# A change to a kernel

A Trainium2 kernel in Tile for eight cores. Each change is traced through the code before it is run; then its result is given, and at the end why.

## The inputs

From the reference program:

~~~python
D_MODEL = 1024
BATCH = 1
SEQ = 1024
DEPTH = 1
GRID_W = 64
CTX_LEN = 256
D_POOL = 1024
POOL_GROUPS = 4
POOL_WINDOWS = (2, 4, 8, 16)
POOL_GW = D_POOL // POOL_GROUPS
D_LRU = 1024
LRU_BLOCKS = 8
LRU_BW = D_LRU // LRU_BLOCKS
LRU_CONV_W = 4
LRU_C = 8.0
D_FF = 3 * D_MODEL
FFN_CONV_W = 3
N_MOD = 6
EPS = 1e-6
D_IN = D_POOL + 2 * D_LRU + 2 * D_MODEL
SPLITS = (D_POOL, D_POOL + D_LRU, D_POOL + 2 * D_LRU, D_POOL + 2 * D_LRU + D_MODEL)
kernel_name = 'hybrid_pool_rglru_convffn_dit_block'
_drawn_inputs = setup_float32
def setup_float32(seed: int = 0) -> dict:
    key = jax.random.key(0)
    ks = jax.random.split(key, 32)
    f32 = jnp.float32
    def nrm(k, shape, scale):
        return jax.random.normal(k, shape, f32) * scale
    p_lam = jax.random.uniform(ks[19], (DEPTH, 2, D_LRU), f32, 0.9, 0.999)
    return {
        'x': nrm(ks[0], (BATCH, SEQ, D_MODEL), 1.0),
        'c': nrm(ks[1], (BATCH, D_MODEL), 1.0),
        'ctx': nrm(ks[2], (BATCH, CTX_LEN, D_MODEL), 1.0),
        'c_ctx': nrm(ks[3], (D_MODEL,), 1.0),
        'w_mod': nrm(ks[4], (DEPTH, D_MODEL, N_MOD * D_MODEL), D_MODEL ** -0.5),
        'b_mod': nrm(ks[5], (DEPTH, N_MOD * D_MODEL), 0.01),
        'g_pre_mix': 1.0 + nrm(ks[6], (DEPTH, D_MODEL), 0.05),
        'g_post_mix': 1.0 + nrm(ks[7], (DEPTH, D_MODEL), 0.05),
        'g_pre_ffn': 1.0 + nrm(ks[8], (DEPTH, D_MODEL), 0.05),
        'g_post_ffn': 1.0 + nrm(ks[9], (DEPTH, D_MODEL), 0.05),
        'w_in': nrm(ks[10], (DEPTH, D_MODEL, D_IN), D_MODEL ** -0.5),
        'pool_w': nrm(ks[11], (DEPTH, POOL_GROUPS, POOL_GW, POOL_GW), POOL_GW ** -0.5),
        'pool_scale': 1.0 + nrm(ks[12], (DEPTH, D_POOL), 0.1),
        'lru_conv_w': nrm(ks[13], (DEPTH, LRU_CONV_W, D_LRU), LRU_CONV_W ** -0.5),
        'lru_conv_b': nrm(ks[14], (DEPTH, D_LRU), 0.01),
        'lru_wa': nrm(ks[15], (DEPTH, 2, LRU_BLOCKS, LRU_BW, LRU_BW), LRU_BW ** -0.5),
        'lru_ba': nrm(ks[16], (DEPTH, 2, D_LRU), 0.01),
        'lru_wx': nrm(ks[17], (DEPTH, 2, LRU_BLOCKS, LRU_BW, LRU_BW), LRU_BW ** -0.5),
        'lru_bx': nrm(ks[18], (DEPTH, 2, D_LRU), 0.01),
        'lru_lambda': jnp.log(p_lam) - jnp.log1p(-p_lam),
        'w_proj_pool': nrm(ks[20], (DEPTH, D_POOL, D_MODEL), D_POOL ** -0.5),
        'w_proj_lru': nrm(ks[21], (DEPTH, D_LRU, D_MODEL), D_LRU ** -0.5),
        'w_out': nrm(ks[22], (DEPTH, D_MODEL, D_MODEL), D_MODEL ** -0.5),
        'w_up': nrm(ks[23], (DEPTH, D_MODEL, 2 * D_FF), D_MODEL ** -0.5),
        'ffn_conv_w': nrm(ks[24], (DEPTH, FFN_CONV_W, FFN_CONV_W, 1, D_FF), 1.0 / FFN_CONV_W),
        'ffn_conv_b': nrm(ks[25], (DEPTH, D_FF), 0.01),
        'w_down': nrm(ks[26], (DEPTH, D_FF, D_MODEL), D_FF ** -0.5),
    }
def setup_float32(seed=0):
    import zlib
    import numpy as np
    out = dict(_drawn_inputs(seed))
    spreads = {}
    factors = {'ctx': 22.851,
     'b_mod': 3.164,
     'lru_conv_b': 6.088,
     'lru_ba': 64.0,
     'lru_bx': 39.628,
     'ffn_conv_b': 8.0}
    for name, (base, spread) in spreads.items():
        noise = np.random.default_rng([zlib.crc32(name.encode()), seed]).standard_normal(out[name].shape)
        drawn = base * np.exp(spread * noise) if base else spread * noise
        out[name] = __import__('jax').numpy.asarray(drawn.astype(out[name].dtype))
    for name, factor in factors.items():
        out[name] = (out[name] * factor).astype(out[name].dtype)
    return out
def setup_inputs():
    return {k: jnp.asarray(v).astype(jnp.bfloat16) for k, v in setup_float32(0).items()}
~~~

## The kernel

This version passes the check below. Parts that the changes do not touch are left out, as marked.

~~~python
import numpy as np
import ml_dtypes
import concourse.bass as bass
from concourse import mybir
from concourse.replica_groups import logical_to_physical_core_id, get_dma_mask_from_physical, CoreAddress
BF = mybir.dt.bfloat16
F32 = mybir.dt.float32
AF = mybir.ActivationFunctionType
OP = mybir.AluOpType
ET = mybir.EngineType
GROUPS = [list(range(8))]
ALL = ("core_a", "core_b", "hbm")
def input_shard_spec():
    return {
        "x": (None, ALL, None),
        "ctx": (None, ALL, None),
        "lru_conv_w": (None, None, ALL),
        "lru_conv_b": (None, ALL),
        "lru_wa": (None, None, ALL, None, None),
        "lru_wx": (None, None, ALL, None, None),
        "lru_ba": (None, None, ALL),
        "lru_bx": (None, None, ALL),
# ... lines 23 to 26 left out
def pool_factors():
    facs = []
    for w in (2, 4, 8, 16):
        def one(n):
            pos = np.arange(n)
            lo = np.clip(pos - w // 2, 0, n)
            hi = np.clip(pos + w - w // 2, 0, n)
            j = np.arange(n)
            m = ((j[None] >= lo[:, None]) & (j[None] < hi[:, None])).astype(np.float64)
            return m / (hi - lo)[:, None]
        r, c = one(16), one(64)
        p = np.arange(128)
        rr = np.stack([r[:, 2 * t + p // 64].T for t in range(8)], axis=1)
        cc = c[:, p % 64].T
        facs.append(np.concatenate([rr.reshape(128, 128), cc], axis=1))
    return np.stack(facs).astype(np.float32)
class Arena:
    def __init__(self, pool):
        self.pool, self.taken = pool, []
    def __call__(self, name, shape, dtype, first, last):
        size = int(np.prod(shape[1:])) * (4 if dtype == F32 else 2)
        size = (size + 31) // 32 * 32
        at = 0
        live = sorted((o, o + s) for o, s, f, l in self.taken if not (l < first or f > last))
        for lo, hi in live:
            if at + size <= lo:
                break
            at = max(at, hi)
        self.taken.append((at, size, first, last))
        return self.pool.tile(shape, dtype, name=name, offset=at)
    def top(self):
        return max(o + s for o, s, _, _ in self.taken)
def kernel(tc, ins, outs):
# ... lines 60 to 64 left out
    with tc.sbuf_pool(name="small", bufs=1) as sm, tc.sbuf_pool(name="arena", bufs=1) as big, \
            tc.psum_pool(name="psum", bufs=1) as pp, \
            tc.manual_schedule():
        A = Arena(big)
        uid = [0]
        def P(bank, dtype=F32, banks=1):
            uid[0] += 1
            n = banks * (512 if dtype == F32 else 1024)
            return pp.tile([128, n], dtype, name=f"ps{uid[0]}", offset=bank * 2048)
        def small(name, shape, dtype=F32):
            return sm.tile(shape, dtype, name=name)
        def after(inst, on):
            tc.add_manual_dep(inst.ins, on.ins.name, mybir.DependencyInfo(mybir.DependencyClass.Sync, mybir.DependencyReason.DATA),
                              reason="keep the DMA queues free for the exchange")
            return inst
        zeros = small("zeros", [128, 512], BF)
        nc.vector.memset(zeros[:], 0.0)
        ccol = small("ccol", [128, 16], BF)
        xown = small("xown", [128, 1024], BF)
        cown = small("cown", [32, 1024], BF)
        ident2 = small("ident2", [128, 2, 128], BF)
        ident, nident = ident2[:, 0, :], ident2[:, 1, :]
        nc.gpsimd.dma_start(out=xown[:], in_=ins["x"][0])
        nc.sync.dma_start(out=cown[:], in_=ins["ctx"][0])
        with nc.allow_non_contiguous_dma("two vectors of 1024 as columns"):
            nc.sync.dma_start(out=ccol[:, 0:8], in_=ins["c"][0].rearrange("(k p) -> p k", p=128))
            nc.sync.dma_start(out=ccol[:, 8:16], in_=ins["c_ctx"][:].rearrange("(k p) -> p k", p=128))
        nc.sync.dma_start(out=ident2[:], in_=ident_d[:, :, :].rearrange("a p c -> p a c"))
        pid = nc.sync.partition_id()
        wmod1 = A("wmod1", [128, 8, 256], BF, 0, 0)
        w_mod_v = ins["w_mod"][0].rearrange("(k p) c -> p k c", p=128)
        nc.sync.dma_start(out=wmod1[:], in_=w_mod_v[:, :, bass.ds(pid * 256, 256)])
        st_a = small("st_a", [21, 128], BF)
        st_b = small("st_b", [66, 128], BF)
        rows = {}
        nrow = {0: 0, 1: 0}
        def vrow(eng, which, key, ap, n):
            at = nrow[which]
            rows[key] = (which, at)
            eng.dma_start(out=(st_a, st_b)[which][at:at + n, :], in_=ap)
            nrow[which] += n
        vrow(nc.sync, 0, "b_mod1", ins["b_mod"][0, bass.ds(pid * 256, 256)].rearrange("(k p) -> k p", p=128), 2)
        vrow(nc.gpsimd, 0, "g_pre_mix", ins["g_pre_mix"][0].rearrange("(k p) -> k p", p=128), 8)
        vrow(nc.gpsimd, 0, "lam", ins["lru_lambda"][0], 2)
        vrow(nc.gpsimd, 0, "conv_w", ins["lru_conv_w"][0], 4)
        vrow(nc.gpsimd, 0, "conv_b", ins["lru_conv_b"][:, :], 1)
        vrow(nc.gpsimd, 0, "ba", ins["lru_ba"][0], 2)
        vrow(nc.gpsimd, 0, "bx", ins["lru_bx"][0], 2)
        win = [A(f"win{b}", [128, 8, 128], BF, 0, 2) for b in range(3)]
        wing = A("wing", [128, 8, 256], BF, 0, 2)
        w_in_v = ins["w_in"][0].rearrange("(k p) c -> p k c", p=128)
        def load_win(b):
            return nc.sync.dma_start(out=win[b][:], in_=w_in_v[:, :, bass.ds(pid * 128 + b * 1024, 128)])
        fac = small("fac", [128, 192])
        nc.sync.dma_start(out=fac[:], in_=fac_d[bass.ds(pid // 2, 1), :, :].rearrange("g p f -> (g p) f"))
        load_win(1)
        wa = small("wa", [128, 2, 128], BF)
        wx = small("wx", [128, 2, 128], BF)
        nc.sync.dma_start(out=wa[:], in_=ins["lru_wa"][0].rearrange("s o c d -> c (s o) d"))
        nc.sync.dma_start(out=wx[:], in_=ins["lru_wx"][0].rearrange("s o c d -> c (s o) d"))
        eps = small("eps", [128, 1])
        nc.vector.memset(eps[:], 1e-6)
        dummy = small("dummy", [128, 1])
        nc.scalar.activation(dummy[:], eps[:], AF.Tanh)
        def warm(n, bank):
            p = P(bank)
            for _ in range(n):
                nc.tensor.matmul(p[:], lhsT=zeros[:, 0:128], rhs=zeros[:], start=True, stop=True)
        warm(11, 7)
        vca = small("vca", [128, 21])
        vcb = small("vcb", [128, 66])
        def col(key, i=0, n=1):
            which, o = rows[key]
            return (vca, vcb)[which][:, o + i:o + i + n]
        ssq = small("ssq", [128, 2])
        junk = small("junk", [128, 1024], BF)
        junka = small("junka", [128, 1024], BF)
        rstd = small("rstd", [128, 2])
        sendh = [A(f"sendh{i}", [128, 2, 160], BF, 0, 2) for i in range(4)]
        nc.scalar.activation(junka[0:32, :], cown[:], AF.Square, accum_out=ssq[0:32, 1:2])
        cth = small("cth", [128, 16])
        nc.scalar.activation(cth[:], ccol[:], AF.Tanh, scale=0.5)
        csil = small("csil", [128, 16])
        csb = small("csb", [128, 2, 8], BF)
        nc.vector.scalar_tensor_tensor(csil[:], cth[:], 1.0, ccol[:], OP.add, OP.mult)
        nc.vector.tensor_scalar(csb[:].rearrange("p a k -> p (a k)"), csil[:], 0.5, None, OP.mult)
        nc.scalar.activation(dummy[:], eps[:], AF.Sqrt)
        nc.vector.scalar_tensor_tensor(junk[:], xown[:], 1.0, xown[:], OP.mult, OP.mult, accum_out=ssq[:, 0:1])
        nc.scalar.activation(rstd[:, 0:1], ssq[:, 0:1], AF.Sqrt, scale=1.0 / 1024, bias=eps[:])
        nc.scalar.activation(rstd[0:32, 1:2], ssq[0:32, 1:2], AF.Sqrt, scale=1.0 / 1024, bias=eps[0:32, :])
        dgx = small("dgx", [128, 128], BF)
        dgc = small("dgc", [32, 32], BF)
        nc.vector.reciprocal(rstd[:, 0:1], rstd[:, 0:1])
        nc.vector.tensor_scalar(dgx[:], ident, rstd[:, 0:1], None, OP.mult)
        nc.vector.reciprocal(rstd[0:32, 1:2], rstd[0:32, 1:2])
        nc.vector.tensor_scalar(dgc[:], ident2[0:32, 0, 0:32], rstd[0:32, 1:2], None, OP.mult)
        ptv = [P(3 + i)[:, 0:320].rearrange("p (k t) -> p k t", k=2) for i in range(4)]
        for k in range(8):
            nc.tensor.matmul(ptv[k // 2][:, k % 2, 0:128], lhsT=xown[:, k * 128:(k + 1) * 128], rhs=dgx[:], start=True, stop=True)
        for k in range(8):
            nc.tensor.matmul(ptv[k // 2][:, k % 2, 128:160], lhsT=cown[:, k * 128:(k + 1) * 128], rhs=dgc[:], start=True, stop=True)
        pva = P(1, BF)
        nc.tensor.transpose(pva[:, 0:21], st_a[:], ident[0:21, 0:21])
        pm = P(2)
        for b in range(2):
            for k in range(8):
                nc.tensor.matmul(pm[:, 2 * b:2 * b + 2], lhsT=wmod1[:, k, b * 128:(b + 1) * 128], rhs=csb[:, :, k],
                                 start=k == 0, stop=k == 7)
        warm(13, 7)
        nc.vector.tensor_copy(sendh[0][:], ptv[0])
        nc.scalar.copy(sendh[1][:], ptv[1])
        nc.vector.tensor_copy(vca[:], pva[:, 0:21])
        modl1 = small("modl1", [128, 2, 2])
        nc.vector.tensor_tensor(modl1[:], pm[:, 0:4].rearrange("p (b j) -> p b j", j=2),
                                col("b_mod1", 0, 2).unsqueeze(2).to_broadcast([128, 2, 2]), OP.add)
        nc.vector.tensor_copy(sendh[2][:], ptv[2])
        nc.scalar.copy(sendh[3][:], ptv[3])
        nssq = small("nssq", [128, 1])
        ssqe = small("ssqe", [128, 1])
        nc.vector.tensor_scalar(nssq[:], ssq[:, 0:1], -1.0, None, OP.mult)
        nc.vector.scalar_tensor_tensor(ssqe[:], ssq[:, 0:1], 1.0 / 1024, eps[:], OP.mult, OP.add)
        moda1 = small("moda1", [128, 8, 4])
        hK = ((0, 2), (2, 2), (4, 2), (6, 2))
        hA = [A(f"hA{i}", [128, 8, n, 160], BF, 0, 2) for i, (_, n) in enumerate(hK)]
        def hk(k):
            return hA[k // 2][:, :, k % 2, :]
        upc = A("upc", [128, 259], BF, 1, 2)
        upx = A("upx", [128, 1027], BF, 1, 2)
        pmat = A("pmat", [128, 8, 16, 64], BF, 0, 1)
        def make_pmat(eng, t):
            eng.tensor_tensor(pmat[:, t], fac[:, 128:192].unsqueeze(1).to_broadcast([128, 16, 64]),
                              fac[:, t * 16:(t + 1) * 16].unsqueeze(2).to_broadcast([128, 16, 64]), OP.mult)
        with tc.collective(replica_groups=GROUPS, shared_outs=[moda1[:]] + [h[:] for h in hA], sems=5) as cc:
            inc_m = cc.remote_dma_broadcast_einops(moda1[:], modl1[:].rearrange("p b j -> p (b j)"), remote_sem=cc.sems[4], repeat="R p f -> S p R f")
            for i, (k0, n) in enumerate(hK):
                inc = cc.remote_dma_broadcast_einops(hA[i][:].rearrange("p r k t -> p r (k t)"),
                                                     sendh[i][:].rearrange("p k t -> p (k t)"),
                                                     remote_sem=cc.sems[i], repeat="R p f -> S p R f")
            cc.wait_inc(cc.sems[4], inc_m, acquire=[moda1[:]])
            nc.gpsimd.memset(upc[:, 0:2], 0.0)
            nc.gpsimd.memset(upc[:, 258:259], 0.0)
            nc.gpsimd.memset(upx[:, 0:2], 0.0)
            nc.gpsimd.memset(upx[:, 1026:1027], 0.0)
            cc.wait_inc(cc.sems[0], inc, acquire=[hA[0][:]])
            make_pmat(nc.gpsimd, 6)
            for i in range(1, 4):
                cc.wait_inc(cc.sems[i], inc, acquire=[hA[i][:]])
        mod1 = moda1[:].rearrange("p r (b j) -> p (r b) j", j=2)
        lam = col("lam", 0, 2)
        nlam = small("nlam", [128, 2])
        nc.vector.tensor_scalar(nlam[:], lam, -1.0, None, OP.mult)
        alam = small("alam", [128, 2])
        nc.vector.tensor_tensor(alam[:], lam, nlam[:], OP.max)
        elam = small("elam", [128, 2])
        nc.scalar.activation(elam[:], alam[:], AF.Exp, scale=-1.0)
        llam = small("llam", [128, 2])
        nc.scalar.activation(llam[:], elam[:], AF.Ln, bias=1.0)
        nc.scalar.activation(dummy[:], eps[:], AF.Tanh)
        hba = small("hba", [128, 4])
        nc.vector.tensor_scalar(hba[:], col("ba", 0, 4), 0.5, None, OP.mult)
        cdiag = small("cdiag", [128, 4, 128], BF)
        for k in range(4):
            nc.vector.tensor_scalar(cdiag[:, k, :], ident, col("conv_w", k), None, OP.mult)
        make_pmat(nc.vector, 0)
        sc_x = small("sc_x", [128, 8])
        sc_c = small("sc_c", [128, 8])
        nc.vector.scalar_tensor_tensor(sc_x[:], mod1[:, 8:16, 0], 1.0, col("g_pre_mix", 0, 8), OP.add, OP.mult)
        nc.vector.scalar_tensor_tensor(sc_c[:], mod1[:, 8:16, 1], 1.0, col("g_pre_mix", 0, 8), OP.add, OP.mult)
        shb = small("shb", [128, 8, 2], BF)
        held = nc.vector.tensor_copy(shb[:], mod1[:, 0:8, :])
        def bc(v):
            return v.unsqueeze(2).to_broadcast([128, 8, 128])
        w1x = A("w1x", [128, 8, 128], BF, 0, 2)
        w1c = A("w1c", [128, 8, 128], BF, 0, 2)
        nc.vector.tensor_tensor(w1x[:], win[1][:], bc(sc_x[:]), OP.mult)
        nc.vector.tensor_tensor(w1c[:], win[1][:], bc(sc_c[:]), OP.mult)
        pb = P(2)
        for k in range(8):
            nc.tensor.matmul(pb[:, 0:2], lhsT=win[1][:, k, :], rhs=shb[:, k, :], start=k == 0, stop=k == 7)
        b1 = small("b1", [128, 2])
        nc.vector.tensor_copy(b1[:], pb[:, 0:2])
        spl = small("spl", [128, 2])
        nc.vector.scalar_tensor_tensor(spl[:], nlam[:], 0.0, llam[:], OP.max, OP.add)
        cs = small("cs", [128, 2])
        nc.vector.tensor_scalar(cs[:], spl[:], -4.0, None, OP.mult)
        ncs = small("ncs", [128, 2])
        nc.vector.tensor_scalar(ncs[:], spl[:], 4.0, None, OP.mult)
        for t in range(1, 4):
            make_pmat(nc.vector, t)
        after(load_win(0), held)
        nc.sync.dma_start(out=wing[:], in_=w_in_v[:, :, bass.ds(pid * 256 + 3072, 256)])
        load_win(2)
        vrow(nc.sync, 1, "b_mod2", ins["b_mod"][0, bass.ds(pid * 512 + 2048, 512)].rearrange("(k p) -> k p", p=128), 4)
        chain = []
        def paced(tile, src, n, lag=3):
            step = tile.shape[1] // n
            for q in range(n):
                d = nc.sync.dma_start(out=tile[:, q * step:(q + 1) * step], in_=src[:, q * step:(q + 1) * step])
                if len(chain) >= lag:
                    after(d, chain[-lag])
                chain.append(d)
        pw = A("pw", [128, 4, 2, 256], BF, 0, 3)
        paced(pw, ins["pool_w"][0].rearrange("g (i c) d -> c g i d", c=128), 1)
        wpp = A("wpp", [128, 8, 1024], BF, 0, 3)
        wpl = A("wpl", [128, 8, 1024], BF, 0, 3)
        for w, key in ((wpp, "w_proj_pool"), (wpl, "w_proj_lru")):
            paced(w, ins[key][0].rearrange("(k p) c -> p k c", p=128), 4)
        def hx(k, half):
            return hk(k)[:, half * 4:half * 4 + 4, 0:128]
        pu = [P(5), P(6), P(7)]
        for k in range(8):
            for half in range(2):
                nc.tensor.matmul(pu[1 + half][:], lhsT=w1x[:, k, :], rhs=hx(k, half), start=k == 0, stop=k == 7)
            nc.tensor.matmul(pu[0][:, :256], lhsT=w1c[:, k, :], rhs=hk(k)[:, :, 128:160], start=k == 0, stop=k == 7)
        nc.scalar.activation(upx[:, 2:514], pu[1][:], AF.Identity, bias=b1[:, 0:1])
        nc.vector.tensor_scalar(upx[:, 514:1026], pu[2][:], b1[:, 0:1], None, OP.add)
        nc.vector.tensor_scalar(upc[:, 2:258], pu[0][:, :256], b1[:, 1:2], None, OP.add)
        xc = A("xc", [128, 1536], BF, 1, 2)
        pcv = [P(0), P(1), P(2)]
        for p, o, n, src in ((pcv[2], 768, 512, lambda k: upx[:, 512 + k:1024 + k]), (pcv[1], 256, 512, lambda k: upx[:, k:k + 512]),
                             (pcv[0], 0, 256, lambda k: upc[:, k:k + 256])):
            for k in range(4):
                nc.tensor.matmul(p[:, :n], lhsT=cdiag[:, k, :], rhs=src(k), start=k == 0, stop=k == 3)
            if o == 256:
                nc.scalar.activation(xc[:, o:o + n], p[:, :n], AF.Identity, bias=col("conv_b"))
            else:
                nc.vector.tensor_scalar(xc[:, o:o + n], p[:, :n], col("conv_b"), None, OP.add)
        nc.gpsimd.tensor_tensor(win[0][:], win[0][:], bc(sc_x[:]), OP.mult)
        nc.gpsimd.tensor_copy(xc[:, 1280:1536], xc[:, 0:256])
        pup = [P(7), P(6)]
        def u_pool(tt):
            t = tt % 4
            for k in range(8):
                nc.tensor.matmul(pup[tt // 4][:, t * 128:(t + 1) * 128], lhsT=hk(k)[:, tt, 0:128],
                                 rhs=win[0][:, k, :], start=k == 0, stop=k == 7)
        u_pool(0)
# ... lines 301 to 309 left out
        def gate(w, d, bank):
            p = P(bank, banks=3)
            if d == 0:
                parts = ((256, 0, 256), (512, 256, 512), (1024, 768, 512))
                view = p[:, 256:1536]
            else:
                parts = ((0, 256, 512), (512, 768, 512), (1024, 0, 256))
                view = p[:, 0:1280]
            for po, xo, n in parts:
                nc.tensor.matmul(p[:, po:po + n], lhsT=w[:, d, :], rhs=xc[:, xo:xo + n], start=True, stop=True)
            return view
        xcd = (xc[:, 0:1280], xc[:, 256:1536])
        a, T, a2, ti = [], [], [], []
        for d in range(2):
            a.append(A(f"a{d}", [128, 1280], F32, 1, 2))
            T.append(A(f"T{d}", [128, 1280], BF, 1, 2))
            a2.append(A(f"a2{d}", [128, 1280], BF, 1, 2))
            ti.append(A(f"ti{d}", [128, 1280], BF, 1, 2))
        tr = [A(f"tr{d}", [128, 1280], F32, 1, 2) for d in range(2)]
        up = A("up", [128, 8, 128], BF, 1, 1)
        for d in range(2):
            nc.scalar.activation(tr[d][:], gate(wa, d, 3 - 3 * d), AF.Tanh, scale=0.5, bias=hba[:, d:d + 1])
            nc.scalar.activation(a[d][:], tr[d][:], AF.Exp, scale=cs[:, d:d + 1], bias=cs[:, d:d + 1])
            if d == 0:
                u_pool(2)
                u_pool(3)
                nc.vector.tensor_copy(up[:, 0:4, :].rearrange("p t c -> p (t c)"), pup[0][:])
        for d in range(2):
            nc.scalar.activation(T[d][:], tr[d][:], AF.Tanh, scale=ncs[:, d:d + 1], bias=ncs[:, d:d + 1])
        nc.gpsimd.tensor_tensor(wing[:, :, 128:256], wing[:, :, 128:256], bc(sc_x[:]), OP.mult)
        for t in (4, 5, 7):
            make_pmat(nc.vector, t)
        for tt in range(4, 8):
            u_pool(tt)
        nc.vector.tensor_copy(up[:, 4:8, :].rearrange("p t c -> p (t c)"), pup[1][:])
        nc.vector.tensor_tensor(win[2][:], win[2][:], bc(sc_x[:]), OP.mult)
        for d in range(2):
            nc.scalar.activation(ti[d][:], gate(wx, d, 3 - 3 * d), AF.Tanh, scale=0.5, bias=hba[:, 2 + d:3 + d])
        for d in range(2):
            nc.gpsimd.tensor_tensor(a2[d][:], a[d][:], a[d][:], OP.mult)
        for key, n in (("pool_scale", 8), ("g_post_mix", 8), ("g_pre_ffn", 8), ("g_post_ffn", 8)):
            vrow(nc.gpsimd, 1, key, ins[key][0].rearrange("(k p) -> k p", p=128), n)
        vrow(nc.gpsimd, 1, "fcw", ins["ffn_conv_w"][0].rearrange("a b o (k p) -> (a b o k) p", p=128), 27)
        vrow(nc.gpsimd, 1, "fcb", ins["ffn_conv_b"][0].rearrange("(k p) -> k p", p=128), 3)
        nc.vector.tensor_tensor(wing[:, :, 0:128], wing[:, :, 0:128], bc(sc_x[:]), OP.mult)
        nc.vector.scalar_tensor_tensor(a2[0][:], a2[0][:], 1.0, T[0][:], OP.add, OP.mult)
        send0 = A("send0", [128, 8, 128], BF, 1, 2)
        for half in range(2):
            p = P(7 - half)
            for t in range(8):
                nc.tensor.matmul(p[:], lhsT=up[:, t, :], rhs=pmat[:, t, half * 8:half * 8 + 8, :], start=t == 0, stop=False)
            for t in range(4):
                nc.tensor.matmul(p[:, t * 128:(t + 1) * 128], lhsT=up[:, half * 4 + t, :], rhs=nident, start=False, stop=t == 3)
            nc.vector.tensor_copy(send0[:, half * 4:(half + 1) * 4, :], p[:].rearrange("p (s t) -> p s t", s=4))
            if half == 0:
                nc.vector.tensor_scalar(ti[0][:], ti[0][:], 1.0, None, OP.add)
                nc.vector.scalar_tensor_tensor(a2[1][:], a2[1][:], 1.0, T[1][:], OP.add, OP.mult)
        nc.vector.tensor_tensor(ti[0][:], ti[0][:], xcd[0], OP.mult)
        for d in range(2):
            nc.scalar.activation(T[d][:], a2[d][:], AF.Sqrt, scale=0.25)
        nc.scalar.activation(dummy[:], eps[:], AF.Gelu_apprx_tanh)
        nc.vector.tensor_scalar(ti[1][:], ti[1][:], 1.0, None, OP.add)
        nc.vector.tensor_tensor(ti[1][:], ti[1][:], xcd[1], OP.mult)
        recv0 = A("recv0", [128, 8, 128], BF, 1, 3)
        def a2a(dst, src, f):
            with tc.collective(replica_groups=GROUPS, shared_outs=[dst[:]], sems=1) as cc:
                inc = cc.remote_dma_broadcast_einops(dst[:].rearrange(f), src, remote_sem=cc.sems[0], rearrange="R p S f -> S p R f")
                cc.wait_inc(cc.sems[0], inc, acquire=[dst[:]])
        a2a(recv0, send0[:], "p r t -> p r t")
        h = T
        nc.vector.tensor_tensor(ti[0][:], ti[0][:], T[0][:], OP.mult)
        nc.vector.tensor_tensor_scan(h[0][:], a[0][:], ti[0][:], 0.0, OP.mult, OP.add)
        nc.vector.tensor_tensor(ti[1][:], ti[1][:], T[1][:], OP.mult)
        nc.vector.tensor_tensor_scan(h[1][:, ::-1], a[1][:, ::-1], ti[1][:, ::-1], 0.0, OP.mult, OP.add)
        wmod2 = A("wmod2", [128, 8, 512], BF, 2, 3)
        paced(wmod2, w_mod_v[:, :, bass.ds(pid * 512 + 2048, 512)], 2)
        wout = A("wout", [128, 8, 1024], BF, 2, 3)
        w_out_v = ins["w_out"][0].rearrange("(k p) c -> p k c", p=128)
        paced(wout[:, 0:4], w_out_v[:, 0:4], 2)
        send1 = A("send1", [128, 8, 2, 128], BF, 1, 2)
        gl = A("gl", [128, 1024], BF, 1, 2)
        for b, bank in ((2, 3), (0, 0), (1, 6)):
            for half in range(2):
                p = P(bank + half)
                for k in range(8):
                    lhsT = wing[:, k, b * 128:(b + 1) * 128] if b < 2 else win[2][:, k, :]
                    nc.tensor.matmul(p[:], lhsT=lhsT, rhs=hx(k, half), start=k == 0, stop=k == 7)
                if b == 2:
                    nc.scalar.activation(gl[:, half * 512:(half + 1) * 512], p[:], AF.Gelu_apprx_tanh, bias=bg[:, 2:3])
                else:
                    sent = nc.scalar.activation(send1[:, half * 4:(half + 1) * 4, b, :], p[:].rearrange("p (s t) -> p s t", s=4), AF.Tanh,
                                         scale=0.5, bias=bg[:, b:b + 1])
        recv1 = A("recv1", [128, 8, 2, 128], BF, 1, 3)
        recv2 = A("recv2", [128, 8, 128], BF, 1, 3)
# ... lines 404 to 408 left out
        pvb = P(5, BF)
        nc.tensor.transpose(pvb[:, 0:66], st_b[:], ident[0:66, 0:66])
        nc.vector.tensor_copy(vcb[:], pvb[:, 0:66])
        pm2 = P(2)
        for b in range(4):
            for k in range(8):
                nc.tensor.matmul(pm2[:, b:b + 1], lhsT=wmod2[:, k, b * 128:(b + 1) * 128], rhs=csb[:, 0, k:k + 1],
                                 start=k == 0, stop=k == 7)
        nc.vector.tensor_tensor(modl2[:], pm2[:, 0:4], col("b_mod2", 0, 4), OP.add)
        with tc.collective(replica_groups=GROUPS, shared_outs=[recv1[:], recv2[:], moda2[:]], sems=3) as cc:
            inc2 = cc.remote_dma_broadcast_einops(recv2[:], send2[:].rearrange("p (s t) -> p s t", s=8), remote_sem=cc.sems[0],
                                                  rearrange="R p S f -> S p R f")
# ... lines 421 to 447 left out
        def project(w, src, gate0, dst, bank):
            for half in range(2):
                p = P(bank + half)
                for j4 in range(4):
                    j = half * 4 + j4
                    for k in range(8):
                        nc.tensor.matmul(p[:, j4 * 128:(j4 + 1) * 128], lhsT=w[:, k, j * 128:(j + 1) * 128], rhs=src[:, k, :],
                                         start=k == 0, stop=k == 7)
                r = gate0 + half * 2
# ... lines 457 to 461 left out
        project(wpl, recv2, 4, m2, 0)
        nc.scalar.activation(dummy[:], eps[:], AF.Sqrt)
        sc_f = small("sc_f", [128, 8])
        gp1 = small("gp1", [128, 8], BF)
# ... lines 466 to 470 left out
        def gain_row(gi, bank):
            for half in range(2):
                p = P(bank + half)
                for k in range(4):
                    kk = half * 4 + k
                    nc.tensor.matmul(p[:, k * 128:(k + 1) * 128], lhsT=(gp1, gp2)[gi][:, kk:kk + 1].to_broadcast([128, 128]), rhs=ident, start=True, stop=True)
                nc.scalar.copy(grow[gi][:, half * 512:(half + 1) * 512], p[:])
        gain_row(0, 2)
        def part_rstd(parts, scale, name, beside=None):
            n = len(parts)
            sq = small(f"sq_{name}", [128, n])
            bs = small(f"bs_{name}", [128, n])
            r = small(f"r_{name}", [128, 1])
            for i, part in enumerate(parts):
                nc.scalar.activation(junka[:, :part.shape[-1]], part, AF.Square, accum_out=sq[:, i:i + 1])
                if beside:
                    beside(i)
                if i < n - 1:
                    nc.vector.scalar_tensor_tensor(bs[:, i:i + 1], sq[:, i:i + 1], scale, eps[:] if i == 0 else bs[:, i - 1:i], OP.mult, OP.add)
            nc.scalar.activation(r[:], sq[:, n - 1:n], AF.Sqrt, scale=scale, bias=bs[:, n - 2:n - 1])
            nc.vector.reciprocal(r[:], r[:])
            return r
        mixcols = ((0, 256), (256, 512), (512, 768), (768, 896), (896, 1024))
        pmx = [P(b) for b in (6, 7, 4, 5, 0)]
        n_ = len(mixcols)
        v = A("v", [128, 1024], BF, 3, 4)
        sm_, sx_, sv_, bm, sxv, svv = (small(n, [128, n_]) for n in ("sm_", "sx_", "sv_", "bm", "sxv", "svv"))
        for i, (c0, c1) in enumerate(mixcols):
            for k in range(8):
                nc.tensor.matmul(pmx[i][:, :c1 - c0], lhsT=mT[k // 4][:, k % 4, :], rhs=wout[:, k, c0:c1], start=k == 0, stop=k == 7)
        warm(9, 1)
        for i, (c0, c1) in enumerate(mixcols):
            pi = pmx[i][:, :c1 - c0]
            j = slice(i, i + 1)
            nc.vector.tensor_tensor(v[:, c0:c1], pi, grow[0][:, c0:c1], OP.mult)
            nc.scalar.activation(junka[:, c0:c1], pi, AF.Square, accum_out=sm_[:, j])
            nc.scalar.activation(junka[:, c0:c1], v[:, c0:c1], AF.Square, accum_out=sv_[:, j])
            nc.vector.scalar_tensor_tensor(junk[:, c0:c1], v[:, c0:c1], 2.0, xown[:, c0:c1], OP.mult, OP.mult, accum_out=sx_[:, j])
            if i < n_ - 1:
                nc.vector.scalar_tensor_tensor(bm[:, j], sm_[:, j], 1.0 / 4096, eps[:] if i == 0 else bm[:, i - 1:i], OP.mult, OP.add)
            if i > 0:
                nc.vector.tensor_tensor(sxv[:, j], sx_[:, 0:1] if i == 1 else sxv[:, i - 1:i], sx_[:, j], OP.add)
                if i < n_ - 1:
                    nc.vector.tensor_tensor(svv[:, j], sv_[:, 0:1] if i == 1 else svv[:, i - 1:i], sv_[:, j], OP.add)
        r1, r2, sq2 = (small(n, [128, 1]) for n in ("r1", "r2", "sq2"))
        l_ = slice(n_ - 1, n_)
        nc.scalar.activation(r1[:], sm_[:, l_], AF.Sqrt, scale=1.0 / 4096, bias=bm[:, n_ - 2:n_ - 1])
        nc.vector.tensor_tensor(svv[:, l_], svv[:, n_ - 2:n_ - 1], sv_[:, l_], OP.add)
        nc.vector.reciprocal(r1[:], r1[:])
        nc.vector.scalar_tensor_tensor(sq2[:], svv[:, l_], r1[:], sxv[:, l_], OP.mult, OP.add)
        nc.vector.scalar_tensor_tensor(sq2[:], sq2[:], r1[:], nssq[:], OP.mult, OP.max)
        nc.scalar.activation(r2[:], sq2[:], AF.Sqrt, scale=1.0 / 1024, bias=ssqe[:])
        nc.scalar.activation(dummy[:], eps[:], AF.Gelu_apprx_tanh)
        nc.vector.reciprocal(r2[:], r2[:])
        dg2 = small("dg2", [128, 128], BF)
        dg12 = small("dg12", [128, 128], BF)
        nc.vector.tensor_scalar(dg2[:], ident, r2[:], None, OP.mult)
        nc.vector.tensor_scalar(dg12[:], ident, r1[:], r2[:], OP.mult, OP.mult)
        kK = ((0, 1), (1, 2), (3, 2), (5, 3))
        h2T = [A(f"h2T{i}", [128, n, 128], BF, 3, 4) for i, (_, n) in enumerate(kK)]
        h2A = [A(f"h2A{i}", [128, 8, n, 128], BF, 3, 4) for i, (_, n) in enumerate(kK)]
        kchunk = {k0 + j: (i, j) for i, (k0, n) in enumerate(kK) for j in range(n)}
        pt = [P(i) for i in range(4)]
        for k in range(8):
            at = pt[(k // 4) * 2 + k % 2][:, (k % 4) // 2 * 128:((k % 4) // 2 + 1) * 128]
            nc.tensor.matmul(at, lhsT=xown[:, k * 128:(k + 1) * 128], rhs=dg2[:], start=True, stop=False)
            nc.tensor.matmul(at, lhsT=v[:, k * 128:(k + 1) * 128], rhs=dg12[:], start=False, stop=True)
        for k in range(8):
            at = pt[(k // 4) * 2 + k % 2][:, (k % 4) // 2 * 128:((k % 4) // 2 + 1) * 128]
            i, j = kchunk[k]
            if k % 2 == 0:
                nc.vector.tensor_scalar(h2T[i][:, j, :], at, sc_f[:, k:k + 1], sh2[:, k:k + 1], OP.mult, OP.add)
            else:
                last = nc.scalar.activation(h2T[i][:, j, :], at, AF.Identity, scale=sc_f[:, k:k + 1], bias=sh2[:, k:k + 1])
        warm(6, 5)
        with tc.collective(replica_groups=GROUPS, shared_outs=[t[:] for t in h2A], sems=4) as cc:
            for i in range(4):
                inc = cc.remote_dma_broadcast_einops(h2A[i][:].rearrange("p r k t -> p r (k t)"), h2T[i][:].rearrange("p k t -> p (k t)"),
# ... lines 549 to 551 left out
        x1 = A("x1", [128, 1024], F32, 3, 5)
        nc.vector.scalar_tensor_tensor(x1[:], v[:], r1[:], xown[:], OP.mult, OP.add)
        wdn = [A(f"wdn{i}", [128, 4, 1024], BF, 3, 5) for i in range(6)]
        w_dn_v = ins["w_down"][0].rearrange("(k p) c -> p k c", p=128)
        for i in range(6):
            d = nc.sync.dma_start(out=wdn[i][:], in_=w_dn_v[:, i * 4:(i + 1) * 4, :])
            after(d, sent if i < 2 else chain[-2])
            chain.append(d)
        PE_TAPS = ((1, 4, 7), (1, 4, 7), (1, 4, 7))
        fdiag = small("fdiag", [128, 4, 3, 128], BF)
        for b in range(3):
            for i, t in enumerate(PE_TAPS[b]):
                nc.gpsimd.tensor_scalar(fdiag[:, i, b, :], ident, col("fcw", t * 3 + b), 0.0, OP.mult, OP.add)
        gp = [A(f"gp{b}", [128, 18, 66], BF, 4, 4) for b in range(3)]
        for b in range(3):
            nc.gpsimd.memset(gp[b][:], 0.0)
        yall = A("yall", [128, 4, 8, 256], BF, 4, 5)
        nc.gpsimd.memset(yall[:].rearrange("p a b c -> p (a b c)"), 0.0)
# ... lines 570 to 573 left out
        def h2x(k, half):
            i, j = kchunk[k]
            return h2A[i][:, half * 4:half * 4 + 4, j, :]
        def up_mm(b, hh, bank):
            p = [P(bank), P(bank + 1)]
            for k in range(8):
                for half in range(2):
                    nc.tensor.matmul(p[half][:], lhsT=wup[:, k, hh, b * 128:(b + 1) * 128], rhs=h2x(k, half), start=k == 0, stop=k == 7)
            return p
        def evac_g(b, p):
            for half in range(2):
                nc.scalar.copy(gp[b][:, 1 + half * 8:9 + half * 8, 1:65], p[half][:].rearrange("p (r c) -> p r c", r=8))
        def evac_u(b, p):
            for half in range(2):
                nc.scalar.copy(us[b][:, half * 512:(half + 1) * 512], p[half][:])
        def tap(b, t, lo=0, n=16):
            return gp[b][:, lo + t // 3:lo + t // 3 + n, t % 3:t % 3 + 64]
        def conv_pe(b, bank):
            p = [P(bank), P(bank + 1)]
            for half in range(2):
                for i, t in enumerate(PE_TAPS[b]):
                    nc.tensor.matmul(p[half][:], lhsT=fdiag[:, i, b, :], rhs=tap(b, t, half * 8, 8), start=i == 0, stop=i == len(PE_TAPS[b]) - 1)
            return p
# ... lines 597 to 612 left out
        def glu(b):
            nc.vector.tensor_tensor(ge[b][:], ge[b][:], us[b][:], OP.mult)
            a2a(gur[b], ge[b][:].rearrange("p (s t) -> p s t", s=8), "p r t -> p r t")
# ... lines 616 to 621 left out
        c0 = conv_pe(0, 6)
        g2 = up_mm(2, 0, 4)
        evac_g(2, g2)
        c1 = conv_pe(1, 0)
# ... lines 626 to 669 left out
~~~

## The check

Each version is built for the chip and then run in the instruction-level simulator with its race detector on. The run must end, and the outputs must be finite and agree with the reference within bounds. A version can fail by a data race, a semaphore race, a deadlock, NaN or inf, wrong values, a read of memory that it has not written, or a refusal by the build. The simulator fills memory that was never written with NaN and refuses most reads of bytes that still belong to an earlier tile. Tile gives a tile its slot at its first write; tiles of one tag take their slots in the order in which the code first writes them, while other ready work may be reordered; a deadlock over slots is found when the kernel is built.

## Change 1, to the kernel above

~~~diff
--- before.py
+++ after.py
@@ -79,16 +79,15 @@
             return inst
         zeros = small("zeros", [128, 512], BF)
         nc.vector.memset(zeros[:], 0.0)
-        ccol = small("ccol", [128, 16], BF)
+        crow = small("crow", [16, 128], BF)
         xown = small("xown", [128, 1024], BF)
         cown = small("cown", [32, 1024], BF)
         ident2 = small("ident2", [128, 2, 128], BF)
         ident, nident = ident2[:, 0, :], ident2[:, 1, :]
-        nc.gpsimd.dma_start(out=xown[:], in_=ins["x"][0])
+        nc.sync.dma_start(out=crow[0:8, :], in_=ins["c"][0].rearrange("(k p) -> k p", p=128))
+        nc.sync.dma_start(out=crow[8:16, :], in_=ins["c_ctx"][:].rearrange("(k p) -> k p", p=128))
+        nc.sync.dma_start(out=xown[:], in_=ins["x"][0])
         nc.sync.dma_start(out=cown[:], in_=ins["ctx"][0])
-        with nc.allow_non_contiguous_dma("two vectors of 1024 as columns"):
-            nc.sync.dma_start(out=ccol[:, 0:8], in_=ins["c"][0].rearrange("(k p) -> p k", p=128))
-            nc.sync.dma_start(out=ccol[:, 8:16], in_=ins["c_ctx"][:].rearrange("(k p) -> p k", p=128))
         nc.sync.dma_start(out=ident2[:], in_=ident_d[:, :, :].rearrange("a p c -> p a c"))
         pid = nc.sync.partition_id()
         wmod1 = A("wmod1", [128, 8, 256], BF, 0, 0)
@@ -141,28 +140,29 @@
         junka = small("junka", [128, 1024], BF)
         rstd = small("rstd", [128, 2])
         sendh = [A(f"sendh{i}", [128, 2, 160], BF, 0, 2) for i in range(4)]
-        nc.scalar.activation(junka[0:32, :], cown[:], AF.Square, accum_out=ssq[0:32, 1:2])
-        cth = small("cth", [128, 16])
-        nc.scalar.activation(cth[:], ccol[:], AF.Tanh, scale=0.5)
-        csil = small("csil", [128, 16])
+        cth = small("cth", [16, 128])
+        nc.scalar.activation(cth[:], crow[:], AF.Tanh, scale=0.5)
+        csil = small("csil", [16, 128])
+        csr = small("csr", [16, 128], BF)
         csb = small("csb", [128, 2, 8], BF)
-        nc.vector.scalar_tensor_tensor(csil[:], cth[:], 1.0, ccol[:], OP.add, OP.mult)
-        nc.vector.tensor_scalar(csb[:].rearrange("p a k -> p (a k)"), csil[:], 0.5, None, OP.mult)
+        nc.vector.scalar_tensor_tensor(csil[:], cth[:], 1.0, crow[:], OP.add, OP.mult)
+        nc.vector.tensor_scalar(csr[:], csil[:], 0.5, None, OP.mult)
         nc.scalar.activation(dummy[:], eps[:], AF.Sqrt)
+        pcs = P(0, BF)
+        nc.tensor.transpose(pcs[:, 0:16], csr[:], ident[0:16, 0:16])
+        nc.scalar.copy(csb[:].rearrange("p a k -> p (a k)"), pcs[:, 0:16])
         nc.vector.scalar_tensor_tensor(junk[:], xown[:], 1.0, xown[:], OP.mult, OP.mult, accum_out=ssq[:, 0:1])
+        sqc = small("sqc", [32, 2])
+        nc.scalar.activation(junka[0:32, 0:512], cown[:, 0:512], AF.Square, accum_out=sqc[:, 0:1])
         nc.scalar.activation(rstd[:, 0:1], ssq[:, 0:1], AF.Sqrt, scale=1.0 / 1024, bias=eps[:])
-        nc.scalar.activation(rstd[0:32, 1:2], ssq[0:32, 1:2], AF.Sqrt, scale=1.0 / 1024, bias=eps[0:32, :])
+        nc.scalar.activation(junka[0:32, 512:1024], cown[:, 512:1024], AF.Square, accum_out=sqc[:, 1:2])
+        nc.vector.scalar_tensor_tensor(sqc[:, 0:1], sqc[:, 0:1], 1.0 / 1024, eps[0:32, :], OP.mult, OP.add)
+        nc.scalar.activation(rstd[0:32, 1:2], sqc[:, 1:2], AF.Sqrt, scale=1.0 / 1024, bias=sqc[:, 0:1])
         dgx = small("dgx", [128, 128], BF)
         dgc = small("dgc", [32, 32], BF)
         nc.vector.reciprocal(rstd[:, 0:1], rstd[:, 0:1])
         nc.vector.tensor_scalar(dgx[:], ident, rstd[:, 0:1], None, OP.mult)
-        nc.vector.reciprocal(rstd[0:32, 1:2], rstd[0:32, 1:2])
-        nc.vector.tensor_scalar(dgc[:], ident2[0:32, 0, 0:32], rstd[0:32, 1:2], None, OP.mult)
         ptv = [P(3 + i)[:, 0:320].rearrange("p (k t) -> p k t", k=2) for i in range(4)]
-        for k in range(8):
-            nc.tensor.matmul(ptv[k // 2][:, k % 2, 0:128], lhsT=xown[:, k * 128:(k + 1) * 128], rhs=dgx[:], start=True, stop=True)
-        for k in range(8):
-            nc.tensor.matmul(ptv[k // 2][:, k % 2, 128:160], lhsT=cown[:, k * 128:(k + 1) * 128], rhs=dgc[:], start=True, stop=True)
         pva = P(1, BF)
         nc.tensor.transpose(pva[:, 0:21], st_a[:], ident[0:21, 0:21])
         pm = P(2)
@@ -170,15 +170,19 @@
             for k in range(8):
                 nc.tensor.matmul(pm[:, 2 * b:2 * b + 2], lhsT=wmod1[:, k, b * 128:(b + 1) * 128], rhs=csb[:, :, k],
                                  start=k == 0, stop=k == 7)
+        for k in range(8):
+            nc.tensor.matmul(ptv[k // 2][:, k % 2, 0:128], lhsT=xown[:, k * 128:(k + 1) * 128], rhs=dgx[:], start=True, stop=True)
+        for k in range(8):
+            nc.tensor.matmul(ptv[k // 2][:, k % 2, 128:160], lhsT=cown[:, k * 128:(k + 1) * 128], rhs=dgc[:], start=True, stop=True)
         warm(13, 7)
-        nc.vector.tensor_copy(sendh[0][:], ptv[0])
-        nc.scalar.copy(sendh[1][:], ptv[1])
         nc.vector.tensor_copy(vca[:], pva[:, 0:21])
+        nc.vector.reciprocal(rstd[0:32, 1:2], rstd[0:32, 1:2])
+        nc.vector.tensor_scalar(dgc[:], ident2[0:32, 0, 0:32], rstd[0:32, 1:2], None, OP.mult)
         modl1 = small("modl1", [128, 2, 2])
         nc.vector.tensor_tensor(modl1[:], pm[:, 0:4].rearrange("p (b j) -> p b j", j=2),
                                 col("b_mod1", 0, 2).unsqueeze(2).to_broadcast([128, 2, 2]), OP.add)
-        nc.vector.tensor_copy(sendh[2][:], ptv[2])
-        nc.scalar.copy(sendh[3][:], ptv[3])
+        for i in range(4):
+            (nc.vector.tensor_copy if i % 2 == 0 else nc.scalar.copy)(sendh[i][:], ptv[i])
         nssq = small("nssq", [128, 1])
         ssqe = small("ssqe", [128, 1])
         nc.vector.tensor_scalar(nssq[:], ssq[:, 0:1], -1.0, None, OP.mult)
@@ -225,7 +229,6 @@
         cdiag = small("cdiag", [128, 4, 128], BF)
         for k in range(4):
             nc.vector.tensor_scalar(cdiag[:, k, :], ident, col("conv_w", k), None, OP.mult)
-        make_pmat(nc.vector, 0)
         sc_x = small("sc_x", [128, 8])
         sc_c = small("sc_c", [128, 8])
         nc.vector.scalar_tensor_tensor(sc_x[:], mod1[:, 8:16, 0], 1.0, col("g_pre_mix", 0, 8), OP.add, OP.mult)
@@ -249,7 +252,7 @@
         nc.vector.tensor_scalar(cs[:], spl[:], -4.0, None, OP.mult)
         ncs = small("ncs", [128, 2])
         nc.vector.tensor_scalar(ncs[:], spl[:], 4.0, None, OP.mult)
-        for t in range(1, 4):
+        for t in range(4):
             make_pmat(nc.vector, t)
         after(load_win(0), held)
         nc.sync.dma_start(out=wing[:], in_=w_in_v[:, :, bass.ds(pid * 256 + 3072, 256)])
@@ -368,8 +371,8 @@
         for d in range(2):
             nc.scalar.activation(T[d][:], a2[d][:], AF.Sqrt, scale=0.25)
         nc.scalar.activation(dummy[:], eps[:], AF.Gelu_apprx_tanh)
-        nc.vector.tensor_scalar(ti[1][:], ti[1][:], 1.0, None, OP.add)
-        nc.vector.tensor_tensor(ti[1][:], ti[1][:], xcd[1], OP.mult)
+        nc.gpsimd.tensor_scalar(ti[1][:], ti[1][:], 1.0, 1.0, OP.add, OP.mult)
+        nc.gpsimd.tensor_tensor(ti[1][:], ti[1][:], xcd[1], OP.mult)
         recv0 = A("recv0", [128, 8, 128], BF, 1, 3)
         def a2a(dst, src, f):
             with tc.collective(replica_groups=GROUPS, shared_outs=[dst[:]], sems=1) as cc:
@@ -490,34 +493,36 @@
             nc.scalar.activation(r[:], sq[:, n - 1:n], AF.Sqrt, scale=scale, bias=bs[:, n - 2:n - 1])
             nc.vector.reciprocal(r[:], r[:])
             return r
-        mixcols = ((0, 256), (256, 512), (512, 768), (768, 896), (896, 1024))
-        pmx = [P(b) for b in (6, 7, 4, 5, 0)]
+        mixcols = ((0, 320), (320, 640), (640, 896), (896, 1024))
+        pmx = [P(b) for b in (6, 7, 4, 5)]
         n_ = len(mixcols)
         v = A("v", [128, 1024], BF, 3, 4)
-        sm_, sx_, sv_, bm, sxv, svv = (small(n, [128, n_]) for n in ("sm_", "sx_", "sv_", "bm", "sxv", "svv"))
+        sm_, sx_, sv_ = (small(n, [128, n_]) for n in ("sm_", "sx_", "sv_"))
+        bm, sxv, svv, r1, r2, sq2 = (small(n, [128, 1]) for n in ("bm", "sxv", "svv", "r1", "r2", "sq2"))
         for i, (c0, c1) in enumerate(mixcols):
             for k in range(8):
                 nc.tensor.matmul(pmx[i][:, :c1 - c0], lhsT=mT[k // 4][:, k % 4, :], rhs=wout[:, k, c0:c1], start=k == 0, stop=k == 7)
         warm(9, 1)
+        def sum_xv(i):
+            c = slice(*mixcols[i])
+            nc.vector.scalar_tensor_tensor(junk[:, c], v[:, c], 2.0, xown[:, c], OP.mult, OP.mult, accum_out=sx_[:, i:i + 1])
         for i, (c0, c1) in enumerate(mixcols):
             pi = pmx[i][:, :c1 - c0]
-            j = slice(i, i + 1)
             nc.vector.tensor_tensor(v[:, c0:c1], pi, grow[0][:, c0:c1], OP.mult)
-            nc.scalar.activation(junka[:, c0:c1], pi, AF.Square, accum_out=sm_[:, j])
-            nc.scalar.activation(junka[:, c0:c1], v[:, c0:c1], AF.Square, accum_out=sv_[:, j])
-            nc.vector.scalar_tensor_tensor(junk[:, c0:c1], v[:, c0:c1], 2.0, xown[:, c0:c1], OP.mult, OP.mult, accum_out=sx_[:, j])
+            nc.scalar.activation(junka[:, c0:c1], pi, AF.Square, accum_out=sm_[:, i:i + 1])
             if i < n_ - 1:
-                nc.vector.scalar_tensor_tensor(bm[:, j], sm_[:, j], 1.0 / 4096, eps[:] if i == 0 else bm[:, i - 1:i], OP.mult, OP.add)
-            if i > 0:
-                nc.vector.tensor_tensor(sxv[:, j], sx_[:, 0:1] if i == 1 else sxv[:, i - 1:i], sx_[:, j], OP.add)
-                if i < n_ - 1:
-                    nc.vector.tensor_tensor(svv[:, j], sv_[:, 0:1] if i == 1 else svv[:, i - 1:i], sv_[:, j], OP.add)
-        r1, r2, sq2 = (small(n, [128, 1]) for n in ("r1", "r2", "sq2"))
-        l_ = slice(n_ - 1, n_)
-        nc.scalar.activation(r1[:], sm_[:, l_], AF.Sqrt, scale=1.0 / 4096, bias=bm[:, n_ - 2:n_ - 1])
-        nc.vector.tensor_tensor(svv[:, l_], svv[:, n_ - 2:n_ - 1], sv_[:, l_], OP.add)
+                nc.scalar.activation(junka[:, c0:c1], v[:, c0:c1], AF.Square, accum_out=sv_[:, i:i + 1])
+            sum_xv(i)
+            if i == n_ - 2:
+                nc.vector.reduce_sum(bm[:], sm_[:, 0:n_ - 1], axis=mybir.AxisListType.X)
+                nc.vector.scalar_tensor_tensor(bm[:], bm[:], 1.0 / 4096, eps[:], OP.mult, OP.add)
+        nc.scalar.activation(r1[:], sm_[:, n_ - 1:n_], AF.Sqrt, scale=1.0 / 4096, bias=bm[:])
+        c = slice(*mixcols[-1])
+        nc.vector.scalar_tensor_tensor(junk[:, c], v[:, c], 1.0, v[:, c], OP.mult, OP.mult, accum_out=sv_[:, n_ - 1:n_])
+        nc.vector.reduce_sum(sxv[:], sx_[:], axis=mybir.AxisListType.X)
+        nc.vector.reduce_sum(svv[:], sv_[:], axis=mybir.AxisListType.X)
         nc.vector.reciprocal(r1[:], r1[:])
-        nc.vector.scalar_tensor_tensor(sq2[:], svv[:, l_], r1[:], sxv[:, l_], OP.mult, OP.add)
+        nc.vector.scalar_tensor_tensor(sq2[:], svv[:], r1[:], sxv[:], OP.mult, OP.add)
         nc.vector.scalar_tensor_tensor(sq2[:], sq2[:], r1[:], nssq[:], OP.mult, OP.max)
         nc.scalar.activation(r2[:], sq2[:], AF.Sqrt, scale=1.0 / 1024, bias=ssqe[:])
         nc.scalar.activation(dummy[:], eps[:], AF.Gelu_apprx_tanh)
~~~

### Trace

1. Hunks in order.
 - Hunk 1: `ccol` [128,16] becomes `crow` [16,128], filled by two row loads; `xown` moves from the gpsimd to the sync queue.
 - Hunk 2: the silu runs on [16,128]; new `csr`; a transpose into bank 0 (`pcs`) fills `csb`; new `sqc` [32,2] replaces `ssq[0:32, 1:2]`; the `dgc` lines and the `ptv` matmuls leave this spot.
 - Hunk 3: the `ptv` matmuls (banks 3 to 6) come back after the `pm` loop; the reciprocal of `rstd[0:32, 1:2]` and the write of `dgc` come back after `vca`; the `sendh` copies are gathered in a loop.
 - Hunks 4 and 5: `make_pmat(nc.vector, 0)` moves later.
 - Hunk 6: two operations on `ti[1]` move to gpsimd.
 - Hunk 7: `mixcols` goes from five pieces to four (banks 6, 7, 4, 5), the statistics are summed with `reduce_sum`, and the last square moves to the vector engine.

2. `crow`. `crow[0:8, :]` takes `c` as (k p) -> k p, and `crow[8:16, :]` takes `c_ctx`. All 16 rows are written before the Tanh and the `scalar_tensor_tensor` read them. Every printed reader of `ccol` was renamed. `ident2` and `xown` are still loaded by DMA before any compute line names them. Each of these reads has its writer earlier in the code.

3. Does `csb` keep its layout? `csr` row r holds block k = r % 8 of vector a = r // 8. `nc.tensor.transpose(pcs[:, 0:16], csr[:], ident[0:16, 0:16])` puts row r into column r, and the copy writes `p (a k)`, so column a*8+k is right: r=0 goes to (0,0), r=9 to (1,1), r=15 to (1,7). The transpose is bf16 to bf16 at unit step with an even count of 16, the form in which the Trainium skill's PSUM page says each element lands at its own address. ScalarE reads PSUM in bf16 legally. Bank 0 has no earlier user in the printed lines. Closed by the tracked write and read of `pcs`.

4. `sqc`. Scalar squares fill columns 0 and 1 over 512 elements each. The vector line turns column 0 into sum/1024 + eps. The Sqrt computes sqc1/1024 + sqc0, which is the mean of all 1024 squares plus eps. `rstd[0:32, 1:2]` then holds the root, not yet inverted. The operands are at partitions 0 to 31 throughout. Arithmetic holds.

5. The order of `dgc`. After the change the code reads, top to bottom:
 `dgc = small("dgc", [32, 32], BF)`
 `nc.vector.tensor_scalar(dgx[:], ident, rstd[:, 0:1], None, OP.mult)`
 the `pva` transpose and the 16 `pm` matmuls,
 eight matmuls with `rhs=dgx[:]`,
 eight matmuls with `rhs=dgc[:]`,
 `warm(13, 7)`, `vca`,
 `nc.vector.reciprocal(rstd[0:32, 1:2], rstd[0:32, 1:2])`
 `nc.vector.tensor_scalar(dgc[:], ident2[0:32, 0, 0:32], rstd[0:32, 1:2], None, OP.mult)`.
 Question: does anything write `dgc` before the first `rhs=dgc[:]`? The old writer was removed from its place above `ptv`, and no other printed line names `dgc`. The declaration writes nothing; a tile gets its slot at its first write.

6. Could dependencies turn the order round? Dependencies come from the history of accesses in the order in which the code traces them. At the matmul k=0 (`ptv[0][:, 0, 128:160]`, `lhsT=cown[:, 0:128]`, 32 rows contracted) that history has no write of `dgc`, so no read-after-write wait is made. The later `tensor_scalar` is recorded as a write after a read: it waits for the matmuls, not the reverse. The kernel also runs under `tc.manual_schedule()`. For k=0, k=4 and k=7 the case is the same: all eight reads precede the only write. The 2 KiB of `dgc` (32 rows of 64 bytes) is unwritten, or has no slot at all, when the tensor engine reads it.

7. What would follow from that read? Never-written SBUF is NaN in the simulator, so each `ptv` column 128 to 159 would become NaN and pass through `sendh` into all eight cores' `hA`. The first event is still the read itself, on every schedule.

8. The rest of hunk 3. `dgx` is written before its eight matmuls. `pm` in bank 2 is finished before `ptv` starts in banks 3 to 6, so no accumulation group is cut by a `start=True`. `ptv` groups are single matmuls, so clearing bits in a bank shared by four slices loses no data. The loop gives `sendh` 0 and 2 to vector and 1 and 3 to scalar, as before. Nothing further here.

9. `pmat`. Index 0 is now made in `range(4)` after `ncs`. Its first reader is the pooling matmul with `rhs=pmat[:, t, ...]`, well below. Indices 0 to 3, 4, 5, 7 and 6 (gpsimd) cover all eight, so this closes.

10. `ti[1]` on gpsimd. All operands are SBUF, legal for GpSimd. `1.0, 1.0, OP.add, OP.mult` is (x+1)*1. Successive Pool instructions are no barrier between cores, but the second one's use of `ti[1]` is a tracked dependency, and so is the cross-engine use by the later vector multiply with `T[1]`.

11. Hunk 7. Pieces are 320, 320, 256 and 128 columns and sum to 1024; 320 fp32 is 1280 bytes, inside a 2048-byte bank. `sm_` columns 0 to 3 come from scalar; `sv_` columns 0 to 2 from scalar and column 3 from the vector line with `accum_out=sv_[:, n_ - 1:n_]`; `sx_` columns from `sum_xv`. At i=2, `bm` sums `sm_[:, 0:3]`, is scaled by 1/4096 and gains eps; the Sqrt adds `sm_[:, 3:4]`/4096. `sxv` and `svv` are reduced after all four columns exist, in fp32. Each `v` product has one PSUM input. The sums match the old ones.

12. Weighing. The other moves close: the layout of `csb`, the halves of `sqc`, the four mix pieces. The certain fault, met in the first phase before any exchange, is the set of eight matmuls that take `dgc` as moving operand ahead of its only write. A build that objects to the missing slot, or NaN later, would be consequences of the same read, so the forecast is a read of memory never written.

Verdict before the run: it reads memory that it has not written, or goes out of bounds (chance of passing: 3 in 100).

### Result

The version read memory that it had not written, or went out of bounds.

~~~text
concourse.bass_interp.WorkerFailure: Worker process crashed during simulation: 1 (exit code 1), 2 (exit code 1), 3 (exit code 1), 4 (exit code 1), 5 (exit code 1), 6 (exit code 1), 7 (exit code 1), 8 (exit code 1)
Worker 1 raised RuntimeError: Attempt to read data for sbuf tensor dgc_185 (id: 39) accessed memory that's uninitialized
(The other workers' errors are in this exception's `raised`, and on stderr.)
~~~

## Trying a fix

Step 5 found this: `dgc_185` in the message is `dgc`, read as `rhs=dgc[:]` by eight matmuls ahead of its only write. The repair must trace the `rstd[0:32, 1:2]` reciprocal and that write before the loop; keeping them after `vca` preserves the changed vector order.

~~~diff
--- before.py
+++ after.py
@@ -173,10 +173,10 @@
         for k in range(8):
             nc.tensor.matmul(ptv[k // 2][:, k % 2, 0:128], lhsT=xown[:, k * 128:(k + 1) * 128], rhs=dgx[:], start=True, stop=True)
+        nc.vector.tensor_copy(vca[:], pva[:, 0:21])
+        nc.vector.reciprocal(rstd[0:32, 1:2], rstd[0:32, 1:2])
+        nc.vector.tensor_scalar(dgc[:], ident2[0:32, 0, 0:32], rstd[0:32, 1:2], None, OP.mult)
         for k in range(8):
             nc.tensor.matmul(ptv[k // 2][:, k % 2, 128:160], lhsT=cown[:, k * 128:(k + 1) * 128], rhs=dgc[:], start=True, stop=True)
         warm(13, 7)
-        nc.vector.tensor_copy(vca[:], pva[:, 0:21])
-        nc.vector.reciprocal(rstd[0:32, 1:2], rstd[0:32, 1:2])
-        nc.vector.tensor_scalar(dgc[:], ident2[0:32, 0, 0:32], rstd[0:32, 1:2], None, OP.mult)
         modl1 = small("modl1", [128, 2, 2])
         nc.vector.tensor_tensor(modl1[:], pm[:, 0:4].rearrange("p (b j) -> p b j", j=2),
~~~

All eight reads of `dgc` now follow its write, so each gets a tracked wait. The vector lines need only `pva` and the Sqrt, both traced earlier, so no cycle of waits arises. No tile or byte is added. The remaining risk is a second fault in the transpose into bank 0, the gpsimd work on `ti[1]` or the four mix pieces, hidden because the first run ended early; none shows in the printed lines. Chance of passing: 90 in 100.

The patched version passed the check.

The patched version passed in the simulator and was not run on a chip. The patch cures the fault and keeps the changed vector order; it gives up nothing that the change set out to do, and no other such place shows. The forecast's "need only `pva` and the Sqrt" is false: the `dgc` write also reads `ident2`, which a DMA traced earlier loads. The other hunks passed together; none was tested alone.

## Why change 1 failed

The deciding rule is in the language's description of Tile: dependencies come from each tile's access history, in traced order. A matmul traced before any write has no writer to wait for. Before the change, the `dgc` write stood above the `ptv` matmuls, so the eight that read `dgc` waited for it.

A chip would be harmed too (not run): TensorE would multiply `cown` by whatever those bytes held, and the context columns broadcast through `sendh` would be wrong.

The trace in hindsight. Steps 5 and 6 decided it, and they hold: the first lists the code order and finds one late write of `dgc`, the second shows that tracking cannot turn that order round.

One doubt was left open. Step 6 says "is unwritten, or has no slot at all", and step 12 repeats it as a possible build objection. The result settles it: the build completed, and the simulator met unwritten bytes.

Step 7's forecast, that the read itself comes before any NaN, is also settled. The pass of the patched version agrees with step 12's view that the other moves close, as far as the check tests them together. The first reader of `pmat` in step 9 is only the first printed one, since lines 301 to 309 are left out.

To carry over. When a change moves an instruction that reads a tile and the write that it needs past each other, on any engine, check that the write is still traced above the read, because Tile makes the read wait only for writes traced earlier.
